# Rotary half-swap copies in the latent-attention phase: issuing queue moved from ScalarE to GpSimd

A Trainium2 kernel in raw Bass, reviewed for correctness before it was run.

## The reference

~~~python
import math
import jax, jax.numpy as jnp
from jax import lax
import numpy as np
D_MODEL = 2048
BATCH = 1
SEQ = 256
DEPTH = 2
N_EVEN = (DEPTH + 1) // 2
N_ODD = DEPTH // 2
EPS = 1e-6
ROPE_BASE = 10000.0
S5_WIDTH = 512
S5_GROUP = 16
S5_GROUPS = S5_WIDTH // S5_GROUP
S5_STATE = 64
RET_HEADS = 6
RET_HEAD_DIM = 256
RET_WIDTH = RET_HEADS * RET_HEAD_DIM
RET_CHUNK = 128
EVEN_IN = S5_WIDTH + 4 * RET_WIDTH
MLA_HEADS = 16
MLA_NOPE = 128
MLA_ROPE = 64
MLA_V = 128
MLA_Q_RANK = 512
MLA_KV_RANK = 512
MLA_DOWN = MLA_Q_RANK + MLA_KV_RANK + MLA_ROPE
ATTN_BLOCK = 128
D_FF = 5632
CONV_WIDTH = 3
kernel_name = "hybrid_s5_retention_mla_convffn"
def rms_norm(x, g):
    xf = x.astype(jnp.float32)
    y = xf * lax.rsqrt(jnp.mean(xf * xf, axis=-1, keepdims=True) + EPS)
    return (y * g.astype(jnp.float32)).astype(x.dtype)
def rope_tables(n, dim):
    inv = ROPE_BASE ** (-jnp.arange(0, dim, 2, dtype=jnp.float32) / dim)
    ang = jnp.arange(n, dtype=jnp.float32)[:, None] * inv[None, :]
    return jnp.cos(ang), jnp.sin(ang)
def apply_rope(x, cos, sin):
    x1, x2 = jnp.split(x, 2, axis=-1)
    return jnp.concatenate([x1 * cos - x2 * sin, x2 * cos + x1 * sin], axis=-1).astype(x.dtype)
def _ssm_combine(e1, e2):
    a1r, a1i, b1r, b1i = e1
    a2r, a2i, b2r, b2i = e2
    return (a2r * a1r - a2i * a1i,
            a2r * a1i + a2i * a1r,
            a2r * b1r - a2i * b1i + b2r,
            a2r * b1i + a2i * b1r + b2i)
def s5_mixer(u, lam_re, lam_im, log_dt, b_re, b_im, c_re, c_im, d_skip, glu_w, glu_b):
    f32 = jnp.float32
    bsz, s, _ = u.shape
    lr, li = lam_re.astype(f32), lam_im.astype(f32)
    dt = jnp.exp(log_dt.astype(f32))[:, None]
    mag = jnp.exp(lr * dt)
    ab_re, ab_im = mag * jnp.cos(li * dt), mag * jnp.sin(li * dt)
    den = lr * lr + li * li
    nr, ni = ab_re - 1.0, ab_im
    f_re = (nr * lr + ni * li) / den
    f_im = (ni * lr - nr * li) / den
    br, bi = b_re.astype(f32), b_im.astype(f32)
    bb_re = f_re[..., None] * br - f_im[..., None] * bi
    bb_im = f_re[..., None] * bi + f_im[..., None] * br
    uf = u.astype(f32)
    ug = uf.reshape(bsz, s, S5_GROUPS, S5_GROUP)
    bu_re = jnp.einsum('bsgh,gph->sbgp', ug, bb_re)
    bu_im = jnp.einsum('bsgh,gph->sbgp', ug, bb_im)
    a_re = jnp.broadcast_to(ab_re[None, None], bu_re.shape)
    a_im = jnp.broadcast_to(ab_im[None, None], bu_im.shape)
    _, _, x_re, x_im = lax.associative_scan(_ssm_combine, (a_re, a_im, bu_re, bu_im), axis=0)
    y = (jnp.einsum('sbgp,ghp->bsgh', x_re, c_re.astype(f32))
         - jnp.einsum('sbgp,ghp->bsgh', x_im, c_im.astype(f32)))
    y = y.reshape(bsz, s, S5_WIDTH) + d_skip.astype(f32) * uf
    y = jax.nn.gelu(y)
    y = y * jax.nn.sigmoid(y @ glu_w.astype(f32) + glu_b.astype(f32))
    return y.astype(u.dtype)
def retention(q, k, v, gamma_log):
    bsz, s, h, dk = q.shape
    dv = v.shape[-1]
    c = RET_CHUNK
    n = s // c
    idx = jnp.arange(c, dtype=jnp.float32)
    diff = idx[:, None] - idx[None, :]
    lg = gamma_log[:, None, None]
    dmask = jnp.where(diff[None] >= 0, jnp.exp(jnp.maximum(diff[None], 0.0) * lg), 0.0)
    xi = jnp.exp((idx[None, :] + 1.0) * gamma_log[:, None])
    zeta = jnp.exp((c - 1.0 - idx[None, :]) * gamma_log[:, None])
    g_chunk = jnp.exp(c * gamma_log)
    def to_chunks(t):
        return t.reshape(bsz, n, c, h, t.shape[-1]).transpose(1, 0, 3, 2, 4)
    def step(r, qkv):
        qc, kc, vc = qkv
        inner = jnp.einsum('bhid,bhjd->bhij', qc, kc) * dmask
        o = (jnp.einsum('bhij,bhjd->bhid', inner, vc)
             + jnp.einsum('bhid,bhde->bhie', qc * xi[None, :, :, None], r))
        r = r * g_chunk[None, :, None, None] + jnp.einsum('bhjd,bhje->bhde', kc * zeta[None, :, :, None], vc)
        return r, o
    r0 = jnp.zeros((bsz, h, dk, dv), jnp.float32)
    _, o = lax.scan(step, r0, (to_chunks(q), to_chunks(k), to_chunks(v)))
    return o.transpose(1, 0, 3, 2, 4).reshape(bsz, s, h, dv)
def even_mixer(hn, w_in, lam_re, lam_im, log_dt, b_re, b_im, c_re, c_im, d_skip, glu_w, glu_b,
               ret_norm, w_out, cos, sin, gamma_log):
    bsz, s, _ = hn.shape
    f32 = jnp.float32
    proj = hn @ w_in
    u, q, k, v, g = jnp.split(proj, [S5_WIDTH, S5_WIDTH + RET_WIDTH, S5_WIDTH + 2 * RET_WIDTH,
                                     S5_WIDTH + 3 * RET_WIDTH], axis=-1)
    y_s5 = s5_mixer(u, lam_re, lam_im, log_dt, b_re, b_im, c_re, c_im, d_skip, glu_w, glu_b)
    q = apply_rope(q.astype(f32).reshape(bsz, s, RET_HEADS, RET_HEAD_DIM), cos[:, None], sin[:, None])
    k = apply_rope(k.astype(f32).reshape(bsz, s, RET_HEADS, RET_HEAD_DIM), cos[:, None], sin[:, None])
    k = k * (RET_HEAD_DIM ** -0.5)
    v = v.astype(f32).reshape(bsz, s, RET_HEADS, RET_HEAD_DIM)
    o = retention(q, k, v, gamma_log)
    o = o * lax.rsqrt(jnp.mean(o * o, axis=-1, keepdims=True) + EPS)
    o = o * ret_norm.astype(f32).reshape(RET_HEADS, RET_HEAD_DIM)
    y_ret = (jax.nn.silu(g.astype(f32)) * o.reshape(bsz, s, RET_WIDTH)).astype(hn.dtype)
    return jnp.concatenate([y_s5, y_ret], axis=-1) @ w_out
def mla_mixer(hn, w_down, q_norm, w_uq, kv_norm, w_ukv, w_out, cos, sin):
    bsz, s, _ = hn.shape
    c = hn @ w_down
    cq, ckv, kr = jnp.split(c, [MLA_Q_RANK, MLA_Q_RANK + MLA_KV_RANK], axis=-1)
    q = (rms_norm(cq, q_norm) @ w_uq).reshape(bsz, s, MLA_HEADS, MLA_NOPE + MLA_ROPE)
    qn = q[..., :MLA_NOPE]
    qr = apply_rope(q[..., MLA_NOPE:], cos[:, None], sin[:, None])
    kr = apply_rope(kr, cos, sin)
    kv = (rms_norm(ckv, kv_norm) @ w_ukv).reshape(bsz, s, MLA_HEADS, MLA_NOPE + MLA_V)
    kn, v = kv[..., :MLA_NOPE], kv[..., MLA_NOPE:]
    scale = (MLA_NOPE + MLA_ROPE) ** -0.5
    outs = []
    for blk in range(s // ATTN_BLOCK):
        s0, s1 = blk * ATTN_BLOCK, (blk + 1) * ATTN_BLOCK
        sc = (jnp.einsum('bqhd,bkhd->bhqk', qn[:, s0:s1], kn[:, :s1])
              + jnp.einsum('bqhr,bkr->bhqk', qr[:, s0:s1], kr[:, :s1])).astype(jnp.float32) * scale
        mask = jnp.arange(s0, s1)[:, None] >= jnp.arange(s1)[None, :]
        sc = jnp.where(mask, sc, -1e30)
        p = jax.nn.softmax(sc, axis=-1).astype(v.dtype)
        outs.append(jnp.einsum('bhqk,bkhd->bqhd', p, v[:, :s1]))
    o = jnp.concatenate(outs, axis=1).reshape(bsz, s, MLA_HEADS * MLA_V)
    return o @ w_out
def conv_ffn(hn, w_up, conv_w, conv_b, w_down):
    a = hn @ w_up
    ap = jnp.pad(a, ((0, 0), (CONV_WIDTH - 1, 0), (0, 0)))
    a = ap[:, :-2] * conv_w[0] + ap[:, 1:-1] * conv_w[1] + ap[:, 2:] * conv_w[2] + conv_b
    gate, val = jnp.split(a, 2, axis=-1)
    return (jax.nn.silu(gate) * val) @ w_down
def setup_inputs(seed: int = 0) -> dict:
    key = jax.random.key(seed)
    ks = jax.random.split(key, 32)
    f32 = jnp.float32
    def nrm(k, shape, std):
        return std * jax.random.normal(k, shape, f32)
    E, O, L = N_EVEN, N_ODD, DEPTH
    G, P, H = S5_GROUPS, S5_STATE, S5_GROUP
    lam_im = jnp.broadcast_to(jnp.pi * jnp.arange(P, dtype=f32), (E, G, P))
    return {
        "x": nrm(ks[0], (BATCH, SEQ, D_MODEL), 1.0),
        "ln_mix_even": 1.0 + nrm(ks[1], (E, D_MODEL), 0.02),
        "w_in_even": nrm(ks[2], (E, D_MODEL, EVEN_IN), D_MODEL ** -0.5),
        "s5_lambda_re": -0.5 + nrm(ks[3], (E, G, P), 0.01),
        "s5_lambda_im": lam_im + 0.0,
        "s5_log_dt": jax.random.uniform(ks[4], (E, G), f32, math.log(1e-3), math.log(1e-1)),
        "s5_b_re": nrm(ks[5], (E, G, P, H), (1.0 / math.sqrt(H)) / math.sqrt(2.0)),
        "s5_b_im": nrm(ks[6], (E, G, P, H), (1.0 / math.sqrt(H)) / math.sqrt(2.0)),
        "s5_c_re": nrm(ks[7], (E, G, H, P), (1.0 / math.sqrt(P)) / math.sqrt(2.0)),
        "s5_c_im": nrm(ks[8], (E, G, H, P), (1.0 / math.sqrt(P)) / math.sqrt(2.0)),
        "s5_d": nrm(ks[9], (E, S5_WIDTH), 1.0),
        "s5_glu_w": nrm(ks[10], (E, S5_WIDTH, S5_WIDTH), S5_WIDTH ** -0.5),
        "s5_glu_b": nrm(ks[11], (E, S5_WIDTH), 0.01),
        "ret_norm": 1.0 + nrm(ks[12], (E, RET_WIDTH), 0.02),
        "w_out_even": nrm(ks[13], (E, D_MODEL, D_MODEL), D_MODEL ** -0.5),
        "ln_mix_odd": 1.0 + nrm(ks[14], (O, D_MODEL), 0.02),
        "mla_w_down": nrm(ks[15], (O, D_MODEL, MLA_DOWN), D_MODEL ** -0.5),
        "mla_q_norm": 1.0 + nrm(ks[16], (O, MLA_Q_RANK), 0.02),
        "mla_w_uq": nrm(ks[17], (O, MLA_Q_RANK, MLA_HEADS * (MLA_NOPE + MLA_ROPE)), MLA_Q_RANK ** -0.5),
        "mla_kv_norm": 1.0 + nrm(ks[18], (O, MLA_KV_RANK), 0.02),
        "mla_w_ukv": nrm(ks[19], (O, MLA_KV_RANK, MLA_HEADS * (MLA_NOPE + MLA_V)), MLA_KV_RANK ** -0.5),
        "w_out_odd": nrm(ks[20], (O, MLA_HEADS * MLA_V, D_MODEL), (MLA_HEADS * MLA_V) ** -0.5),
        "ln_ffn": 1.0 + nrm(ks[21], (L, D_MODEL), 0.02),
        "ffn_w_up": nrm(ks[22], (L, D_MODEL, 2 * D_FF), D_MODEL ** -0.5),
        "ffn_conv_w": nrm(ks[23], (L, CONV_WIDTH, 2 * D_FF), CONV_WIDTH ** -0.5),
        "ffn_conv_b": nrm(ks[24], (L, 2 * D_FF), 0.01),
        "ffn_w_down": nrm(ks[25], (L, D_FF, D_MODEL), D_FF ** -0.5),
        "ln_final": 1.0 + nrm(ks[26], (D_MODEL,), 0.02),
    }
def reference(x, ln_mix_even, w_in_even, s5_lambda_re, s5_lambda_im, s5_log_dt, s5_b_re, s5_b_im,
              s5_c_re, s5_c_im, s5_d, s5_glu_w, s5_glu_b, ret_norm, w_out_even, ln_mix_odd,
              mla_w_down, mla_q_norm, mla_w_uq, mla_kv_norm, mla_w_ukv, w_out_odd, ln_ffn,
              ffn_w_up, ffn_conv_w, ffn_conv_b, ffn_w_down, ln_final):
    s = x.shape[1]
    ret_cos, ret_sin = rope_tables(s, RET_HEAD_DIM)
    mla_cos, mla_sin = rope_tables(s, MLA_ROPE)
    gamma_log = jnp.log(1.0 - 2.0 ** (-5.0 - jnp.arange(RET_HEADS, dtype=jnp.float32)))
    h = x
    for layer in range(DEPTH):
        i = layer // 2
        if layer % 2 == 0:
            h = h + even_mixer(rms_norm(h, ln_mix_even[i]), w_in_even[i], s5_lambda_re[i], s5_lambda_im[i],
                               s5_log_dt[i], s5_b_re[i], s5_b_im[i], s5_c_re[i], s5_c_im[i], s5_d[i],
                               s5_glu_w[i], s5_glu_b[i], ret_norm[i], w_out_even[i],
                               ret_cos, ret_sin, gamma_log)
        else:
            h = h + mla_mixer(rms_norm(h, ln_mix_odd[i]), mla_w_down[i], mla_q_norm[i], mla_w_uq[i],
                              mla_kv_norm[i], mla_w_ukv[i], w_out_odd[i], mla_cos, mla_sin)
        h = h + conv_ffn(rms_norm(h, ln_ffn[layer]), ffn_w_up[layer], ffn_conv_w[layer],
                         ffn_conv_b[layer], ffn_w_down[layer])
    return rms_norm(h, ln_final)
_drawn_inputs = setup_inputs
def setup_inputs(seed=0):
    import zlib
    import numpy as np
    out = dict(_drawn_inputs(seed))
    spreads = {}
    factors = {'s5_lambda_re': 64.0,
     's5_lambda_im': 43.856,
     's5_log_dt': 44.336,
     's5_b_re': 62.912,
     's5_b_im': 61.504,
     's5_c_re': 61.64,
     's5_c_im': 61.688,
     's5_glu_b': 8.0,
     'ret_norm': 5.074,
     'ln_mix_odd': 8.0,
     'mla_q_norm': 8.0,
     'mla_kv_norm': 8.0,
     'ln_ffn': 2.873,
     'ffn_conv_b': 5.871,
     'ln_final': 8.421}
    for name, (base, spread) in spreads.items():
        noise = np.random.default_rng([zlib.crc32(name.encode()), seed]).standard_normal(out[name].shape)
        drawn = base * np.exp(spread * noise) if base else spread * noise
        out[name] = __import__('jax').numpy.asarray(drawn.astype(out[name].dtype))
    for name, factor in factors.items():
        out[name] = (out[name] * factor).astype(out[name].dtype)
    return out
~~~

## The kernel before

This version passed the check below.

Parts that the change does not touch are left out, as marked.

~~~python
import math
from contextlib import ExitStack
import numpy as np
import concourse.bass as bass
from concourse import mybir
P = 128
T = 256
D = 2048
KD = D // P
S5W, S5G, S5H, S5P = 512, 32, 16, 64
RH, RD = 6, 256
MH, MN, MR, MV = 16, 128, 64, 128
RANK = 512
KR = RANK // P
DFF = 5632
FS = DFF // 256
GS = FS // 2
GK = 2 * GS
EPS = 1e-6
BU = (7, 4, 7, 5)
MAGIC = 12582912.0
SLOTS = 4
VEC = {}
# ... lines 24 to 28 left out
NVEC = _c
IN_P0, IN_E0 = 0, 0
OE_P0, OE_E0 = IN_P0 + 104, IN_E0 + 26
UPP, DNP = 8 * GS, 8 * 8
F0_P0, F0_E0 = OE_P0 + 32, OE_E0 + 8
MD_P0, MD_E0 = F0_P0 + 2 * (UPP + DNP), F0_E0 + 2 * (2 * GS + 8)
MP_P0 = MD_P0 + 18
OO_P0, OO_E0 = MP_P0 + 32, MD_E0 + 5
F1_P0, F1_E0 = OO_P0 + 32, OO_E0 + 8
END_P = F1_P0 + 2 * (UPP + DNP)
def at(c, s=0, r=None):
    return c if r is None else r * s + c
def build(nc, A, out):
    fp32, f32r, i32 = mybir.dt.float32, mybir.dt.float32r, mybir.dt.int32
    ALU, ACT, AX = mybir.AluOpType, mybir.ActivationFunctionType, mybir.AxisListType
# ... lines 44 to 46 left out
    with ctx:
        def sb(name, shape, dt=fp32, c=ctx):
            return c.enter_context(nc.sbuf_tensor(name, shape, dt))
        def sem(name):
            return ctx.enter_context(nc.semaphore(name))
        H = sb("H", [P, KD, T])
        XS = sb("XS", [P, KD, 2 * T], f32r)
# ... lines 54 to 68 left out
        YE = sb("YE", [P, 12, 2 * T], f32r, even)
        s5o = ExitStack()
        E = sb("E", [P, 2, 2, 2, T], fp32, s5o)
# ... lines 72 to 82 left out
        S = sb("S", [P, 3, 2, 2, T], fp32, even)
# ... lines 84 to 88 left out
        U = sb("U", [P, KR, T], fp32, even)
        BT = sb("BT", [P, KR, 2, P], fp32, even)
# ... lines 91 to 109 left out
        YO = sb("YO", [P, KD, 2 * T], f32r, odd)
        CS = sb("CS", [P, 2 * KR, 2 * T], f32r, odd)
# ... lines 112 to 115 left out
        QS = sb("QS", [P, T], fp32, odd)
        rct = sb("rct", [P, 4], fp32, odd)
        QN = sb("QN", [P, 2, T], fp32, odd)
        KN = sb("KN", [P, 2, T], fp32, odd)
        QX = sb("QX", [P, T], fp32, odd)
        QRp = sb("QRp", [P, T], fp32, odd)
        KX = sb("KX", [P, T], fp32, odd)
# ... lines 123 to 131 left out
        PT = Cf[:, 10 * P:16 * P].rearrange("p (h n) -> p h n", h=2)
        ffn = ExitStack()
        YF = sb("YF", [P, GK, 2 * T], f32r, ffn)
# ... lines 135 to 141 left out
        XF = sb("XF", [P, KD, T], fp32, ffn)
        ffn.close()
        rnb = rn[:, :].unsqueeze(1).broadcast_to([P, 2, T])
        FINAL_DVE = 5
        PS = ctx.enter_context(nc.psum_tensor("PS", [P, 8, 512], fp32))
# ... lines 147 to 150 left out
        piece_done = sem("piece_done")
        bank_free = sem("bank_free")
        x_in = [sem(f"x_in{i}") for i in range(4)]
        small_in = sem("small_in")
# ... lines 155 to 172 left out
        def _(sp):
# ... lines 174 to 177 left out
            def stream(name, p0, units, n, base=0):
                u0, w = p0 // 2, A[name]
                turns = units // 4
                with sp.Fori(0, turns) as r:
                    for i in range(4):
                        load(u0 + i, 4, r, w[ds(r * 4 + (base + i), 1), :, :].rearrange("a p n -> p (a n)"), n)
# ... lines 184 to 190 left out
            for i in range(4):
# ... lines 192 to 195 left out
                else:
                    load(i, 0, None, A["w_in"][i, :, :], 2048)
            with sp.Fori(0, 12) as r:
                for i in range(4):
                    load(4 + i, 4, r, A["w_in"][ds(r * 4 + (4 + i), 1), :, :].rearrange("a p n -> p (a n)"), 2048)
# ... lines 201 to 207 left out
            load(u0 + 3, 0, None, A["w_ukv"][1, :, :], 2048)
            with sp.Fori(0, 3) as r:
                for i in range(2):
                    load(u0 + 2 * i + 4, 4, r, A["w_uq"][ds(r * 2 + (i + 2), 1), :, :].rearrange("a p n -> p (a n)"), 1536)
# ... lines 212 to 276 left out
        cl_ready = sem("cl_ready")
        sw_done = sem("sw_done")
        kb_free = sem("kb_free")
        v2_ready = sem("v2_ready")
        kr_ready = sem("kr_ready")
        qx_ready = sem("qx_ready")
        qr_ready = sem("qr_ready")
        sc_done = sem("sc_done")
        sc_read = sem("sc_read")
# ... lines 286 to 299 left out
        def _(act):
# ... lines 301 to 349 left out
            def even_head(r, h0, s5, glu=False):
                p0, e0 = 8 + 16 * h0, 2 + 4 * h0
                H_ = lambda c, s: at(c + s * h0, s, r)
                S_ = lambda c, s: at(c + s * (h0 - 1), s, r)
# ... lines 354 to 366 left out
                def stage():
                    if h0 == 1:
                        act.wait_ge(bank_free, 2)
                        act.wait_ge(bt_ready, 2)
                    else:
# ... lines 372 to 422 left out
                act.wait_ge(piece_done, at(p0 + 12, 16, r))
                act.wait_ge(bank_free, at(e0 + 2, 4, r))
                act.activation(Vr[:, 0, :], PS[:, pair(e0 + 2), 0:T], ACT.Copy, scale=rtok[:, 0:1])
                act.activation(Vr[:, 1, :], PS[:, pair(e0 + 2) + 1, 0:T], ACT.Copy, scale=rtok[:, 1:2]).then_inc(bank_free, 1)
                if h0 == 0:
                    act.wait_ge(bt_psum, 8)
# ... lines 429 to 449 left out
            def root_and_gate(r, g):
                act.wait_ge(ovar_ready, at(g + 1, 1, r))
                act.activation(nwt[:, 1, :], nwt[:, 0, :], ACT.Sqrt).then_inc(osd_ready, 1)
                act.wait_ge(bank_free, at(6 + 4 * g, 4, r))
                act.activation(kq[:, :, :], Gr[:, :, :], ACT.Silu).then_inc(gs_ready, 1)
            def round_y(r, g):
# ... lines 456 to 459 left out
            even_head(None, 1, True)
            with act.Fori(0, 2) as r:
                even_head(r, 2, True)
            even_head(None, 4, True)
# ... lines 464 to 466 left out
            def out_projection(n, p0):
                with act.Fori(0, 3) as r:
                    for i in range(2):
                        splits(p0 + 4 * i + 4, 8, r)
# ... lines 471 to 476 left out
            def feed_forward(layer, n, p0, e0):
                for half in range(2):
                    p = p0 + half * (UPP + DNP)
                    e = e0 + half * (2 * GS + 8)
                    s0 = (2 * layer + half) * GS
                    def up(r, j0, kinds, first, last=False):
                        q = p + 8 * j0
                        if first:
                            first_step(n, q + 4)
                        else:
                            splits(q + 4, 8, r)
                        splits(q + 8, 8, r, kinds)
                        act.wait_ge(cws_ready, at(s0 + j0 + 1, 1, r))
                        act.wait_ge(bank_free, at(e + 2 * j0 + 2, 2, r))
                        for t in range(2):
                            ins = act.activation(cvo[:, 1, t, :], apad[:, 1, t, 2:T + 2], ACT.Identity,
                                                 bias=cws[:, 4 * t + 11:4 * t + 12], scale=cws[:, 4 * t + 10:4 * t + 11])
                        ins.then_inc(vc_ready, 1)
                        if last:
                            split(q + 12, 0, None, "down")
                        act.wait_ge(cv_ready, at(s0 + j0 + 1, 1, r))
                        if s0 + j0:
                            act.wait_ge(hid_ready, at(s0 + j0, 1, r))
                        act.activation(sg[:, :, :], cvo[:, 0, :, :], ACT.Silu).then_inc(silu_ready, 1)
                        if last:
                            split(q + 13, 0, None, "down")
                        act.wait_ge(hid_ready, at(s0 + j0 + 1, 1, r))
                        if r is None:
                            dh = YF[:, 2 * j0:2 * j0 + 2, 0:T]
                        else:
                            dh = YF[:, ds(r * 2 + 2 * j0, 2), 0:T]
                        act.activation(dh, hid[:, :, :], ACT.Copy).then_inc(hh_ready, 1)
                    up(None, 0, ("std",) * 4, half == 0)
                    with act.Fori(0, GS - 2) as r:
                        up(r, 1, ("std",) * 4, False)
                    up(None, GS - 1, ("down",) * 4, False, True)
                    q = p + UPP
                    splits(q + 6, kinds=("down",) * 6)
                    if half == 1 and n < 3:
                        round_x(n + 1, 0)
                    with act.Fori(0, 3) as r:
                        for i in (1, 2):
                            splits(q + 8 * i + 4, 16, r, ("down",) * 8)
                            if half == 1 and n < 3:
                                round_x(n + 1, i, 2, r)
                    splits(q + 60, kinds=("down",) * 4)
                    if half == 0:
                        splits(q + 64)
                    elif n < 3:
                        splits(q + 64, kinds=("std",) * 3)
                        round_x(n + 1, 7)
                        split(q + 67, 0, None)
            out_projection(1, OE_P0)
            act.wait_ge(piece_done, F0_P0)
            act.wait_ge(bank_free, F0_E0)
            act.dma_start(cw[:, :, :], A["conv"][0, :, :, :]).then_inc(conv_in, 16)
            feed_forward(0, 1, F0_P0, F0_E0)
            act.wait_ge(piece_done, MD_P0)
            act.wait_ge(bank_free, MD_E0)
            act.dma_start(caus[:, :], A["caus"]).then_inc(odd_loads, 16)
            act.dma_start(mcos[:, :], A["mcos"]).then_inc(odd_loads, 16)
            act.dma_start(msin[:, :], A["msin"]).then_inc(odd_loads, 16)
            def csquare(j):
                act.wait_ge(bank_free, MD_E0 + (2 + j if j else 1))
                if j >= 2:
                    act.wait_ge(csum_done, j - 1)
                act.activation(txn[:, j % 2, :, :], C8[:, 2 * j:2 * j + 2, :], ACT.Square).then_inc(csq_ready, 1)
            def croot(w):
                n = (T, 2)[w]
                act.wait_ge(cvar_ready, w + 1)
                act.activation(nwt[:, 1, 0:n], nwt[:, 0, 0:n], ACT.Sqrt).then_inc(csd_ready, 1)
            def swap_halves(x):
                for i in range(4):
                    act.dma_start(QS[32 * i:32 * i + 32, :], x[32 * (i ^ 1):32 * (i ^ 1) + 32, :]).then_inc(sw_done, 16)
            def round_c(j):
                act.wait_ge(ct_ready, j + 1)
                act.activation(CS[:, 2 * j:2 * j + 2, 0:T], cn[:, j % 2, :, :], ACT.Copy).then_inc(ch_ready, 1)
            q = MD_P0
            splits(q + 4, kinds=("std",) * 2)
            root(2)
            splits(q + 6)
            csquare(0)
            splits(q + 10)
            csquare(1)
            act.wait_ge(bank_free, MD_E0 + 2)
            swap_halves(KX)
            splits(q + 14, kinds=("std",) * 3)
            croot(0)
            split(q + 17, 0, None)
            csquare(2)
            split(q + 18, 0, None)
            round_c(0)
            round_c(1)
            split(q + 19, 0, None)
            round_c(2)
            split(q + 20, 0, None, "uq")
            csquare(3)
            round_c(3)
            split(q + 21, 0, None, "uq")
            def exponentials(r, c0):
                for h in range(2):
                    act.wait_ge(mx_ready, at(2 * c0 + h + 1, 4, r))
                    act.activation(Sc[:, h, 0:P], Sc[:, h, 0:P], ACT.Exp, bias=st8[:, h, 0:1],
                                   accum_out=st8[:, h, 2:3])
                    act.activation(Sc[:, h, P:3 * P], Sc[:, h, P:3 * P], ACT.Exp, bias=st8[:, h, 1:2],
                                   accum_out=st8[:, h, 3:4]).then_inc(ex_ready, 1)
            def attended(r, c0):
                for h in range(2):
                    act.wait_ge(pt_done, at(2 * c0 + h + 1, 4, r))
                    act.activation(PT[:, h, :], PS[:, 6 + h, 0:3 * P], ACT.Copy).then_inc(pt_ready, 1)
                act.wait_ge(at_done, at(c0 + 1, 2, r))
                dy = YO[:, 2 * c0:2 * c0 + 2, 0:T] if r is None else YO[:, ds(r * 4 + 2 * c0, 2), 0:T]
                act.activation(dy, PS[:, 3, :].rearrange("p (a t) -> p a t", a=2), ACT.Copy).then_inc(ah_ready, 1)
            def keys(r, c0):
                if c0:
                    act.wait_ge(sc_done, at(2 * c0, 4, r))
                act.activation(KN[:, :, :], PS[:, 3:5, 0:T], ACT.Copy).then_inc(kb_free, 1)
            def query_rope(r, c0):
                act.wait_ge(qr_ready, at(c0 + 1, 2, r))
                act.activation(QX[:, :], PS[:, 2, 0:T], ACT.Copy).then_inc(qx_ready, 1)
                act.wait_ge(qx_ready, at(c0 + 1, 2, r))
                swap_halves(QX)
            def copy_values():
                act.activation(V2[:, :, :], PS[:, 5, :].rearrange("p (a t) -> p a t", a=2),
                               ACT.Copy).then_inc(v2_ready, 1)
            def pair_body(r, c0, last=False):
                p0 = MP_P0 + 4 * c0
                splits(p0 + 2, 8, r, ("std",) * 2)
                act.wait_ge(piece_done, at(p0 + 2, 8, r))
                query_rope(r, c0)
                exponentials(r, c0 - 1)
                splits(p0 + 4, 8, r, ("std", "std") if last else ("uq", "uq"))
                act.wait_ge(piece_done, at(p0 + 4, 8, r))
                keys(r, c0)
                attended(r, c0 - 1)
                copy_values()
            act.wait_ge(piece_done, MP_P0 + 2)
            keys(None, 0)
            copy_values()
            croot(1)
            splits(MP_P0 + 4, kinds=("uq", "uq"))
            act.wait_ge(piece_done, MP_P0 + 4)
            query_rope(None, 0)
            pair_body(None, 1)
            with act.Fori(0, 2) as r:
                pair_body(r, 2)
                pair_body(r, 3)
            pair_body(None, 6)
            pair_body(None, 7, True)
            splits(OO_P0 + 2, kinds=("std",) * 2)
            exponentials(None, 7)
            attended(None, 7)
            out_projection(3, OO_P0)
            act.wait_ge(piece_done, F1_P0)
            act.wait_ge(bank_free, F1_E0)
            act.dma_start(cw[:, :, :], A["conv"][1, :, :, :]).then_inc(conv_in, 16)
            feed_forward(1, 3, F1_P0, F1_E0)
            act.wait_ge(bank_free, F1_E0 + 2 * (2 * GS + 8))
            act.activation(lot, H[:, 14:16, :], ACT.Square).then_inc(last_sq, 1)
            act.wait_ge(var_ready, 5)
            act.activation(nwt[:, 1, 0:2], nwt[:, 0, 0:2], ACT.Sqrt).then_inc(sd_ready, 1)
            act.wait_ge(fin_norm, 2)
            act.activation(rn[:, :], PS[:, 6, 0:T], ACT.Copy).then_inc(rn_ready, 1)
            for k in range(8):
                j = (0, 5, 1, 2, 6, 3, 4, 7)[k]
                if j < FINAL_DVE:
                    act.wait_ge(fin_ready, j + 1)
                else:
                    act.wait_ge(fin_pool, j - FINAL_DVE + 1)
                act.dma_start(out[:, 2 * j:2 * j + 2, :], H[:, 2 * j:2 * j + 2, :]).then_inc(stored, 16)
            act.wait_ge(stored, 16 * 8)
        @block.vector
        def _(dve):
            V = nc.vector
            def split(p, s, r, kind="std"):
                u = p // 2
                off, n = geometry(kind, p)
                dve.wait_ge(hi_ready, at(p + 1, s, r))
                V.tensor_tensor(lo[:, p % SLOTS, 0:n], raw[:, u % SLOTS, off:off + n], f(hi[:, p % SLOTS, 0:n]),
                                ALU.subtract).then_inc(lo_ready, 1)
            def splits(p, s=0, r=None, kinds=("std",) * 4):
                for i, k in enumerate(kinds):
                    split(p + i, s, r, k)
            def add_residual(p_end, e, sp_, se, r, j0, n=None):
                dve.wait_ge(piece_done, at(p_end, sp_, r))
                b = pair(e)
                h = H[:, 2 * j0:2 * j0 + 2, :] if r is None else H[:, ds(r * 4 + 2 * j0, 2), :]
                V.tensor_tensor(h, h, PS[:, b:b + 2, 0:T], ALU.add).then_inc(bank_free, 1)
                if n == 4:
                    dve.drain()
                    for t in range(2):
                        c = VEC["g_fin"] + 2 * j0 + t
# ... lines 669 to 691 left out
            def scale_banks(d, p_end, e, sp_=0, r=None):
                dve.wait_ge(piece_done, at(p_end, sp_, r))
                b = pair(e)
                V.tensor_tensor(d, PS[:, b:b + 2, 0:T], rn2, ALU.mult).then_inc(bank_free, 1)
            def inv_rms(psum, width, var_sem, sd_sem, count, out_=rn[:, :], tmp=nwt[:, 2, :]):
                V.tensor_scalar(nwt[:, 0, :], psum, 1.0 / width, EPS, ALU.mult, ALU.add).then_inc(var_sem, 1)
# ... lines 698 to 830 left out
            def even_head(r, h0, s5, glu=False):
                p0, e0 = 8 + 16 * h0, 2 + 4 * h0
                H_ = lambda c, s: at(c + s * h0, s, r)
                S_ = lambda c, s: at(c + s * (h0 - 1), s, r)
                def rotate(d, p_end, e):
# ... lines 836 to 840 left out
                    V.tensor_tensor(rb, PS[:, b:b + 2, 0:T], sinR[:, :].unsqueeze(1).broadcast_to([P, 2, T]),
                                    ALU.mult).then_inc(bank_free, 1)
                    dve.drain()
                    V.tensor_tensor(d[:, 0, :], ra[:, 0], rb[:, 1], ALU.subtract)
# ... lines 845 to 922 left out
            even_head(None, 1, True)
            with dve.Fori(0, 2) as r:
                even_head(r, 2, True)
            even_head(None, 4, True)
# ... lines 927 to 931 left out
            def out_projection(n, p0, e0):
                with dve.Fori(0, 3) as r:
                    for i in range(2):
                        splits(p0 + 4 * i + 4, 8, r)
# ... lines 936 to 941 left out
            def feed_forward(layer, n, p0, e0):
                for half in range(2):
# ... lines 944 to 977 left out
                    up(None, 0, ("std",) * 4, half == 0)
                    with dve.Fori(0, GS - 2) as r:
                        up(r, 1, ("std",) * 4, False)
                    up(None, GS - 1, ("down",) * 4, False, True)
# ... lines 982 to 985 left out
                    add_residual(q + 8, ed, 0, 0, None, 0, m)
                    with dve.Fori(0, 3) as r:
                        for i in (1, 2):
                            splits(q + 8 * i + 4, 16, r, ("down",) * 8)
# ... lines 990 to 1023 left out
            def rotary(dst_, x, swapped):
                dve.drain()
                V.tensor_tensor(rt[:, 0, :], x, mcos[:, :], ALU.mult)
                dve.wait_ge(sw_done, swapped)
                V.tensor_tensor(rt[:, 1, :], QS[:, :], msin[:, :], ALU.mult)
                dve.drain()
                for d, rows in dst_:
                    ins = V.tensor_tensor(d[rows, :], rt[rows, 0, :], rt[rows, 1, :], ALU.add)
                ins.then_inc(qr_ready, 1)
            def c_banks(j):
                scale_banks(C8[:, 2 * j:2 * j + 2, :], MD_P0 + (6 + 4 * j if j else 4), MD_E0 + (1 + j if j else 0))
            q = MD_P0
            splits(q + 4, kinds=("std",) * 2)
# ... lines 1037 to 1039 left out
            dve.wait_ge(piece_done, q + 6)
            V.tensor_tensor(KX[:, :], PS[:, pair(MD_E0 + 1), 0:T], rn[:, :], ALU.mult).then_inc(bank_free, 1)
            splits(q + 10)
            c_banks(1)
# ... lines 1044 to 1056 left out
            dve.wait_ge(odd_loads, 48)
            rotary([(KRz[:, 0, :], upper), (KRz[:, 1, :], lower)], KX[:, :], 64)
            dve.drain()
            c_pair(2)
# ... lines 1061 to 1091 left out
            def queries(r, c0):
                dve.wait_ge(qx_ready, at(c0 + 1, 2, r))
                V.tensor_copy(QN[:, :, :], PS[:, 0:2, 0:T]).then_inc(qn_ready, 1)
            def pair_body(r, c0, last=False):
# ... lines 1096 to 1100 left out
                splits(p0 + 4, 8, r, ("std", "std") if last else ("uq", "uq"))
                rotary([(QRp, slice(0, P))], QX[:, :], at(64 * (c0 + 2), 128, r))
                attended_low(r, c0 - 1)
            cnorm(1)
            splits(MP_P0 + 4, kinds=("uq", "uq"))
            queries(None, 0)
            rotary([(QRp, slice(0, P))], QX[:, :], 128)
            pair_body(None, 1)
            with dve.Fori(0, 2) as r:
                pair_body(r, 2)
                pair_body(r, 3)
# ... lines 1112 to 1129 left out
        def _(pool):
            G = nc.gpsimd
            def sum_squares(n, e, pairs=KD // 2):
                pool.wait_ge(sum_done, n)
                pool.drain()
                G.memset(acc[:, :, :], 0.0)
                with pool.Fori(0, pairs) as r:
                    pool.drain()
                    pool.wait_ge(bank_free, r + (e + 1))
                    h = H[:, ds(r * 2, 2), :]
                    G.tensor_tensor(sq[:, :, :], h, h, ALU.mult)
# ... lines 1141 to 1219 left out
                    pool.wait_ge(prod_ready, at(6 * h0 + 3 * k + j + 1, 6, r))
                    G.tensor_tensor(e[:, 0, :, n:2 * n], g1[:, 0, :, 0:n], g2[:, 1, :, 0:n], ALU.subtract)
                    G.tensor_tensor(e[:, 1, :, n:2 * n], g1[:, 1, :, 0:n], g2[:, 0, :, 0:n], ALU.add).then_inc(comb_done, 1)
            def rotate_in(k, h0, r):
                m = 4 * h0 + 2 * k
                pool.drain()
                pool.wait_ge(bu_copied, at(m + 2, 4, r))
                if m:
                    pool.wait_ge(c_done, at(m // 2, 2, r))
                G.tensor_copy(magst[:, :], mag[:, m:m + 2] if r is None else mag[:, ds(r * 4 + m, 2)])
                e = E[:, k]
                G.tensor_tensor(sT1, sB, e[:, 0:1].broadcast_to([P, 2, 2, T]), ALU.mult)
                G.tensor_tensor(sT2, sB, e[:, 1:2].broadcast_to([P, 2, 2, T]), ALU.mult)
                pool.drain()
                G.tensor_tensor(sB[:, 0], sT1[:, 0], sT2[:, 1], ALU.add)
                G.tensor_tensor(sB[:, 1], sT1[:, 1], sT2[:, 0], ALU.subtract).then_inc(w_ready, 1)
            def s5_chunk(h0, r):
                phasors(0, h0, r)
                rotate_in(0, h0, r)
                pool.wait_ge(cst_in, at(16 * h0 + 16, 16, r))
                G.tensor_tensor(Cst[:, :, 2, :], Cst[:, :, 0, :], minus[:, 0:1].unsqueeze(2).broadcast_to([P, 4, 32]),
                                ALU.mult)
                G.tensor_tensor(Cst[:, :, 1, :], Cst[:, :, 1, :], minus[:, 0:1].unsqueeze(2).broadcast_to([P, 4, 32]),
                                ALU.mult).then_inc(cneg_ready, 1)
                phasors(1, h0, r)
                rotate_in(1, h0, r)
            G.memset(minus[:, :], -1.0)
            pool.wait_ge(small_in, 16)
            s5_magnitude()
            s5_powers()
            first_phasors()
            s5_chunk(0, None)
            with pool.Fori(0, 3) as r:
                s5_chunk(1, r)
            def feed_forward(layer, n, e0):
                for half in range(2):
                    e = e0 + half * (2 * GS + 8)
                    s0 = (2 * layer + half) * GS
                    if half == 0:
                        pool.wait_ge(conv_in, 16 * (layer + 1))
                        pool.wait_ge(rn_ready, layer + 1)
                    def convolve(r, j0):
                        s = GS * half + j0
                        if s0 + j0:
                            pool.wait_ge(hid_ready, at(s0 + j0, 1, r))
                        src = cw[:, s, :] if r is None else cw[:, ds(r + s, 1), :].rearrange("p a c -> p (a c)")
                        G.tensor_copy(cws[:, :], src).then_inc(cws_ready, 1)
                        pool.drain()
                        pool.wait_ge(bank_free, at(e + 2 * j0 + 1, 2, r))
                        w = lambda i: cws[:, 0:8].rearrange("p (t c) -> p t c", t=2)[:, :, i:i + 1].broadcast_to([P, 2, T])
                        for i in (1, 0):
                            G.tensor_tensor(ctmp[:, i, :, :], apad[:, 0, :, i:T + i], w(i), ALU.mult)
                        for t in range(2):
                            G.tensor_scalar(cvo[:, 0, t, :], apad[:, 0, t, 2:T + 2], cws[:, 4 * t + 2:4 * t + 3],
                                            cws[:, 4 * t + 3:4 * t + 4], ALU.mult, ALU.add)
                        pool.drain()
                        G.tensor_tensor(cvo[:, 0], cvo[:, 0], ctmp[:, 1], ALU.add)
                        pool.drain()
                        G.tensor_tensor(cvo[:, 0], cvo[:, 0], ctmp[:, 0], ALU.add).then_inc(cv_ready, 1)
                    if s0 == 0:
                        convolve(None, 0)
                        with pool.Fori(0, GS - 1) as r:
                            convolve(r, 1)
                    else:
                        with pool.Fori(0, GS) as r:
                            convolve(r, 0)
                sum_squares(n, e0 + 4 * GS + 8, 8 if n < 4 else 7)
            sum_squares(1, OE_E0)
            feed_forward(0, 2, F0_E0)
            sum_squares(3, OO_E0)
            feed_forward(1, 4, F1_E0)
            pool.wait_ge(rn_ready, 3)
            for j in range(FINAL_DVE, 8):
                G.tensor_tensor(H[:, 2 * j:2 * j + 2, :], XF[:, 2 * j:2 * j + 2, :], rnb, ALU.mult).then_inc(fin_pool, 1)
        @block.tensor
        def _(pe):
            mm = nc.tensor.matmul
            def tile(p, k, n, c, width=256):
                o = k * width + c
                return hi[:, p % SLOTS, o:o + P], lo[:, p % SLOTS, o:o + P]
            def by_high(bank, wh, x, first):
                mm(PS[:, bank, 0:T], wh, x[:, 0:T], start=first, stop=False)
                mm(PS[:, bank, 0:T], wh, x[:, T:2 * T], start=False, stop=False)
            def by_low(bank, wl, x, last):
                return mm(PS[:, bank, 0:T], wl, x[:, 0:T], start=False, stop=last)
            def piece(p, s, r):
                pe.wait_ge(lo_ready, at(p + 1, s, r))
            def std_piece(p, i, bank, mov, s=0, r=None, nk=4, pieces=4):
                pe.wait_ge(hi_ready, at(p + 1, s, r))
                for ft in range(2):
                    for k in range(nk):
                        kk = i * nk + k
                        wh, _ = tile(p, k, nk, ft * P)
                        by_high(bank + ft, wh, mov(kk), kk == 0)
                piece(p, s, r)
                for ft in range(2):
                    for k in range(nk):
                        _, wl = tile(p, k, nk, ft * P)
                        ins = by_low(bank + ft, wl, mov(i * nk + k), i == pieces - 1 and k == nk - 1)
                ins.then_inc(piece_done, 1)
            def step(p, e, mov, s=0, se=0, r=None, before=None, after=None):
                if e >= 2:
                    pe.wait_ge(bank_free, at(e - 1, se, r))
                for i in range(4):
                    if before:
                        before(i)
                    std_piece(p + i, i, pair(e), mov, s, r)
                    if after:
                        after(i)
            XSk = lambda k: XS[:, k, :]
            def norm_sum(n):
                pe.wait_ge(ssq_ready, n)
                mm(PS[:, 7, 0:T], ones[:, :], acc[:, 0, :], start=True, stop=False)
                mm(PS[:, 7, 0:T], ones[:, :], acc[:, 1, :], start=False, stop=True).then_inc(sum_done, 1)
            def final_norm():
                pe.wait_ge(ssq_ready, 4)
                for tt in range(2):
                    for t in range(4):
                        if tt == 0 and t == 2:
                            pe.wait_ge(last_sq, 1)
                        ins = mm(PS[:, 7, tt:tt + 1], sums[:, t, tt * P:(tt + 1) * P], ones[:, 0:1], start=t == 0, stop=t == 3)
                ins.then_inc(sum_done, 1)
                pe.wait_ge(diag_ready, 1)
                for bank, o in ((7, T), (6, 0)):
                    for tt in range(2):
                        ins = mm(PS[:, bank, o + tt * P:o + (tt + 1) * P], ones[:, :], rdiag[:, tt, :], start=True, stop=True)
                    ins.then_inc(fin_norm, 1)
            def x_squares(c):
                pe.wait_ge(sq_ready, c + 1)
                for k in range(4):
                    ins = mm(PS[:, 7, 0:T], ones[:, :], (sT1, sT2)[c % 2][:, k // 2, k % 2, :], start=c == 0 and k == 0,
                             stop=c == 3 and k == 3)
                ins.then_inc(sq_added if c < 3 else sum_done, 1)
            def x_split(n):
                return lambda i: pe.wait_ge(xl_ready, 8 * n + 2 * i + 2)
            pe.wait_ge(ones_set, 1)
            for p in range(8):
                if p % 2 == 0:
                    x_split(0)(p // 2)
                std_piece(p, p // 2, pair(p % 2), XSk)
                for c in {1: (0,), 3: (1,), 4: (2, 3)}.get(p, ()):
                    x_squares(c)
            pe.wait_ge(small_in, 32)
            pe.wait_ge(bank_free, 1)
            for t in range(2):
                ins = mm(PS[:, 7, T + t:T + t + 1], rn[:, t * P:(t + 1) * P], ident[:, 0:1], start=True, stop=True)
# ... lines 1366 to 1376 left out
            def even_head(r, h0, s5, glu=False):
                p0, e0 = 8 + 16 * h0, 2 + 4 * h0
                H_ = lambda c, s: at(c + s * h0, s, r)
                S_ = lambda c, s: at(c + s * (h0 - 1), s, r)
# ... lines 1381 to 1419 left out
                step(p0 + 4, e0 + 1, XSk, 16, 4, r, after=after_q)
                pe.wait_ge(bank_free, at(e0 + 1, 4, r))
                b = pair(e0 + 2)
                for i in range(4):
# ... lines 1424 to 1452 left out
                def after_g(i):
                    if i == 1:
                        pe.wait_ge(pm_ready, H_(1, 1))
                        pe.wait_ge(bank_free, at(e0 + 3, 4, r))
                        if h0:
                            pe.wait_ge(yt_ready, H_(0, 1))
# ... lines 1459 to 1472 left out
            even_head(None, 1, True)
            with pe.Fori(0, 2) as r:
                even_head(r, 2, True)
            even_head(None, 4, True)
# ... lines 1477 to 1479 left out
            def out_projection(p0, e0, mov, before):
                step(p0, e0, mov, before=before)
                step(p0 + 4, e0 + 1, mov)
                with pe.Fori(0, 3) as r:
                    for i in range(2, 4):
                        step(p0 + 4 * i, e0 + i, mov, 8, 2, r)
            def feed_forward(layer, n, p0, e0):
                for half in range(2):
# ... lines 1488 to 1494 left out
                    step(p + 4, e + 1, XSk)
                    with pe.Fori(0, GS // 2) as r:
                        for j in range(4):
                            step(p + 8 + 4 * j, e + 2 + j, XSk, 16, 4, r)
                    q, ed = p + UPP, e + 2 * GS
                    def down(i0, r):
                        pe.wait_ge(bank_free, at(ed + i0 - 1, 2, r))
                        for i in range(8):
                            pc = q + 8 * i0 + i
# ... lines 1504 to 1517 left out
                    down(1, None)
                    with pe.Fori(0, 3) as r:
                        down(2, r)
                        down(3, r)
# ... lines 1522 to 1529 left out
            def c_squares(j):
# ... lines 1531 to 1534 left out
                ins.then_inc(csum_done, 1)
            step(q, MD_E0, XSk, before=x_split(2), after=lambda i: norm_sum(2) if i == 2 else None)
            for i in range(2):
                pc = q + 4 + i
                piece(pc, 0, None)
                if i == 0:
                    pe.wait_ge(bank_free, MD_E0)
                for k in range(8):
                    by_high(pair(MD_E0 + 1), hi[:, pc % SLOTS, k * P:(k + 1) * P], XS[:, 8 * i + k, :], 8 * i + k == 0)
                for k in range(8):
                    ins = by_low(pair(MD_E0 + 1), lo[:, pc % SLOTS, k * P:(k + 1) * P], XS[:, 8 * i + k, :], 8 * i + k == KD - 1)
                ins.then_inc(piece_done, 1)
            def query_squares():
# ... lines 1548 to 1553 left out
                ins.then_inc(csum_done, 1)
            step(q + 6, MD_E0 + 2, XSk, after=lambda i: c_squares(0) if i == 2 else None)
            step(q + 10, MD_E0 + 3, XSk, after=lambda i: c_squares(1) if i == 2 else None)
            step(q + 14, MD_E0 + 4, XSk)
            def queries(p0, c0, r):
                if c0:
                    pe.wait_ge(lo_ready, at(p0 + 2, 8, r))
                    pe.wait_ge(qn_ready, at(c0, 2, r))
                    pe.wait_ge(qx_ready, at(c0, 2, r))
                else:
                    pe.wait_ge(lo_ready, p0 + 4)
                    pe.wait_ge(bank_free, MD_E0 + 5)
                    pe.wait_ge(cl_ready, 4)
                for b in range(3):
# ... lines 1568 to 1576 left out
            def keys_values(p0, c0, r):
                if c0 == 0:
                    pe.wait_ge(lo_ready, p0 + 2)
                    pe.wait_ge(cl_ready, 2)
                    pe.wait_ge(bank_free, MD_E0 + 4)
                else:
                    pe.wait_ge(lo_ready, at(p0 + 4, 8, r))
# ... lines 1584 to 1602 left out
            def scores(c0, r):
                pe.wait_ge(kb_free, at(c0 + 1, 2, r))
                pe.wait_ge(qr_ready, at(c0 + 2, 2, r))
                for h in range(2):
                    if c0:
# ... lines 1608 to 1636 left out
            pair_body(None, 1)
            with pe.Fori(0, 2) as r:
                pair_body(r, 2)
                pair_body(r, 3)
# ... lines 1641 to 1671 left out
def kernel(**inputs):
# ... lines 1673 to 1726 left out
    A = {k: nc.dram_tensor("in_" + k, v.shape, mybir.dt.from_np(v.dtype), kind="ExternalInput").ap()
         for k, v in data.items()}
    out = nc.dram_tensor("out", (P, KD, T), mybir.dt.float32, kind="ExternalOutput").ap()
# ... lines 1730 to 1734 left out
~~~

## The change

The rotary embedding in the MLA layer needs a copy of its operand with 32-row halves exchanged, made by four SBUF-to-SBUF DMAs into `QS`. The change takes these DMAs, and the wait on `qx_ready` before them, off the busy ScalarE program. GpSimd issues them instead: one swap of `KX`, then one swap of `QX` for each of the eight head pairs. GpSimd waits on `bank_free`, `qr_ready` and `qx_ready` for the source data and for `QS` to be free, and `sw_done` counts completions as before.

~~~diff
--- before.py
+++ after.py
@@ -544,11 +544,8 @@
             def croot(w):
                 n = (T, 2)[w]
                 act.wait_ge(cvar_ready, w + 1)
                 act.activation(nwt[:, 1, 0:n], nwt[:, 0, 0:n], ACT.Sqrt).then_inc(csd_ready, 1)
-            def swap_halves(x):
-                for i in range(4):
-                    act.dma_start(QS[32 * i:32 * i + 32, :], x[32 * (i ^ 1):32 * (i ^ 1) + 32, :]).then_inc(sw_done, 16)
             def round_c(j):
                 act.wait_ge(ct_ready, j + 1)
                 act.activation(CS[:, 2 * j:2 * j + 2, 0:T], cn[:, j % 2, :, :], ACT.Copy).then_inc(ch_ready, 1)
             q = MD_P0
@@ -557,10 +554,8 @@
             splits(q + 6)
             csquare(0)
             splits(q + 10)
             csquare(1)
-            act.wait_ge(bank_free, MD_E0 + 2)
-            swap_halves(KX)
             splits(q + 14, kinds=("std",) * 3)
             croot(0)
             split(q + 17, 0, None)
             csquare(2)
@@ -593,10 +588,8 @@
                 act.activation(KN[:, :, :], PS[:, 3:5, 0:T], ACT.Copy).then_inc(kb_free, 1)
             def query_rope(r, c0):
                 act.wait_ge(qr_ready, at(c0 + 1, 2, r))
                 act.activation(QX[:, :], PS[:, 2, 0:T], ACT.Copy).then_inc(qx_ready, 1)
-                act.wait_ge(qx_ready, at(c0 + 1, 2, r))
-                swap_halves(QX)
             def copy_values():
                 act.activation(V2[:, :, :], PS[:, 5, :].rearrange("p (a t) -> p a t", a=2),
                                ACT.Copy).then_inc(v2_ready, 1)
             def pair_body(r, c0, last=False):
@@ -1286,8 +1279,22 @@
                 sum_squares(n, e0 + 4 * GS + 8, 8 if n < 4 else 7)
             sum_squares(1, OE_E0)
             feed_forward(0, 2, F0_E0)
             sum_squares(3, OO_E0)
+            def swap_halves(x):
+                for i in range(4):
+                    pool.dma_start(QS[32 * i:32 * i + 32, :], x[32 * (i ^ 1):32 * (i ^ 1) + 32, :]).then_inc(sw_done, 16)
+            pool.wait_ge(bank_free, MD_E0 + 2)
+            swap_halves(KX)
+            pool.wait_ge(qr_ready, 1)
+            pool.wait_ge(qx_ready, 1)
+            swap_halves(QX)
+            pool.wait_ge(qx_ready, 2)
+            swap_halves(QX)
+            with pool.Fori(0, 3) as r:
+                for c in (2, 3):
+                    pool.wait_ge(qx_ready, at(c + 1, 2, r))
+                    swap_halves(QX)
             feed_forward(1, 4, F1_E0)
             pool.wait_ge(rn_ready, 3)
             for j in range(FINAL_DVE, 8):
                 G.tensor_tensor(H[:, 2 * j:2 * j + 2, :], XF[:, 2 * j:2 * j + 2, :], rnb, ALU.mult).then_inc(fin_pool, 1)
~~~

## The check

The check is the build for the chip, then a run in the instruction-level simulator with its race detector on. The run must end, and the outputs must be finite and agree with the reference within bounds. The ways it can end:

A. it passes
B. a data race: two accesses to the same memory (SBUF, PSUM or DRAM) that nothing orders, a PSUM bank conflict among them
C. a semaphore race: a wait that different increments can meet, or an increment or clear that is not ordered with a wait and can change what the wait sees
D. deadlock or hang: instructions wait on each other for ever, whether the build finds the cycle, the simulator stops, or the run times out
E. NaN or inf turns up in an output or on the way
F. wrong values: finite, but they differ from the reference by more than the check allows
G. a read of memory that was never written or still holds another tile's data, or an access out of bounds
H. the build refuses the kernel: no space, an operand or instruction that the hardware rules do not allow, or a check of the builder such as low-precision accumulation
I. the chip stops the program with an error

## The review, before the run

**Where the swaps stand in GpSimd's program (least trusted).** An engine runs its waits in program order, so the position of the new block matters as much as its own waits. The Pool order is now `sum_squares(1, OE_E0)`, `feed_forward(0, 2, F0_E0)`, `sum_squares(3, OO_E0)`, the swaps, then `feed_forward(1, 4, F1_E0)`.

`sum_squares(3, OO_E0)` sums squares of the residual after the odd output projection. It belongs after attention, while the swaps belong inside it.

The numbers:
- `GS` = 11, `OE_E0` = 26 and `F0_E0` = 34. `MD_E0` = 34 + 2·(22 + 8) = 94, and `OO_E0` = `MD_E0 + 5` = 99.
- `pool.wait_ge(sum_done, 3)` can pass. The x norm, `norm_sum(1)` and `norm_sum(2)` supply three increments, the last inside the first MLA down step.
- Trip r = 0 then executes `pool.wait_ge(bank_free, r + (e + 1))`, which is `bank_free >= 100`.
- The MLA down phase frees five banks: `c_banks(0)`, the `KX` scaling and `c_banks(1..3)`. The count stops at 99. The pair phase adds nothing to `bank_free`, since `OO_E0` is only five above `MD_E0`.
- Increment 100 is the first `add_residual` of the odd output projection. Its matmuls contract over all 16 tiles of `YO`, so all eight pairs must have been attended.

What attention needs:
- DVE reaches `rotary([(KRz[:, 0, :], upper), (KRz[:, 1, :], lower)], KX[:, :], 64)` and stops at `dve.wait_ge(sw_done, swapped)` with 64.
- The only increments of `sw_done` in view are the four DMAs of `swap_halves`, all now on Pool behind the wait for 100. The old ScalarE calls are removed.
- With DVE stopped, `c_pair(2)` does not run. ScalarE then has no `ct_ready` of 3 for `round_c(2)`.
- No `qr_ready` arrives, so neither `query_rope` nor `scores` proceeds. The output projection never starts.

The cycle is closed. Pool waits for `bank_free` 100, which needs attention. Attention needs `sw_done` 64, which Pool would issue only after that wait. No other shown line breaks it.

**Counts inside the new block, taken alone.** There is one `KX` swap, two single `QX` swaps and 3 × 2 in the loop, so nine swaps and 9 × 64 on `sw_done`. The eight `query_rope` calls are c0 = 0, 1, then 2 and 3 over two trips, then 6 and 7. `at(c + 1, 2, r)` gives 3 to 8, which matches. The DVE thresholds of 64, 128 and `64 * (c0 + 2)` with step 128 also match.

**`QS` reuse.** The first `QX` swap waits for `qr_ready` 1, after the `KX` rotary has read `QS`. Later ones wait for `qx_ready`. ScalarE raises that only after `qr_ready, at(c0 + 1, 2, r)`, so the previous reader has finished. This ordering is safe.

**`KX` and `QX` as sources.** The `KX` write carries `bank_free` 96, and the new wait is `MD_E0 + 2` = 96. `QX` is covered by `qx_ready`. Its next overwrite is behind `qr_ready`, which follows the `sw_done` wait. This is safe.

**Semaphore races.** All four DMAs of one swap must finish before the count reaches the next multiple of 64, and the next swap starts only after DVE has consumed that count. No mixed increments meet a wait.

**Shapes and legality.** The four copies have the same 32-row slices and fp32 dtype as before. A plain SBUF-to-SBUF DMA from GpSimd is allowed. GpSimd descriptors use an SBUF scratch area, a small build risk because the allocation code is only partly shown.

**Numerics.** The arithmetic is unchanged. No output is produced if the program stops in the MLA phase.

Chances: A 2%, B 1%, C 1%, D 92%, E 0.5%, F 0.5%, G 0.5%, H 2%, I 0.5%.

Forecast: D.

## The result

The version deadlocked.

~~~text
DeadlockException: Deadlock detected!
simulate(): machine quiescent with 42 timeline(s) still parked — deadlock:
  core 0 I-12964: parked on DeviceAcquire { device: Engine { engine: PE, component: WAIT_STAGE }, role: OTHER, parts: DeviceParts { mask: 65535, mode: 0 } }
  core 0 I-12964: parked on SemWait { wait: SyncWait { sync_type: semaphore, id: 176, ant_name: Some("csq_ready"), wait_mode: sem_ge_imm, wait_value: Some(4), wait_reg: None }, receive_overhead_ns: 29 }
  core 0 I-12965: parked on DeviceAcquire { device: Engine { engine: PE, component: WAIT_STAGE }, role: OTHER, parts: DeviceParts { mask: 65535, mode: 0 } }
  core 0 I-12966: parked on DeviceAcquire { device: Engine { engine: PE, component: WAIT_STAGE }, role: OTHER, parts: DeviceParts { mask: 65535, mode: 0 } }
  core 0 I-12967: parked on DeviceAcquire { device: Engine { engine: PE, component: WAIT_STAGE }, role: OTHER, parts: DeviceParts { mask: 65535, mode: 0 } }
  core 0 I-12968: parked on DeviceAcquire { device: Engine { engine: PE, component: WAIT_STAGE }, role: OTHER, parts: DeviceParts { mask: 65535, mode: 0 } }
  core 0 I-12969: parked on DeviceAcquire { device: Engine { engine: PE, component: WAIT_STAGE }, role: OTHER, parts: DeviceParts { mask: 65535, mode: 0 } }
  core 0 I-12970: parked on DeviceAcquire { device: Engine { engine: PE, component: WAIT_STAGE }, role: OTHER, parts: DeviceParts { mask: 65535, mode: 0 } }
  core 0 I-12971: parked on DeviceAcquire { device: Engine { engine: PE, component: WAIT_STAGE }, role: OTHER, parts: DeviceParts { mask: 65535, mode: 0 } }
  core 0 I-12973: parked on DeviceAcquire { device: Engine { engine: PE, component: ISSUE_QUEUE }, role: OTHER, parts: DeviceParts { mask: 65535, mode: 0 } }
  core 0 I-16862: parked on SemWait { wait: SyncWait { sync_type: semaphore, id: 106, ant_name: Some("lo_ready"), wait_mode: sem_ge_reg, wait_value: None, wait_reg: Some("SP_tmp_439") }, receive_overhead_ns: 0 }
  core 0 I-17050: parked on SemWait { wait: SyncWait { sync_type: semaphore, id: 108, ant_name: Some("bank_free"), wait_mode: sem_ge_reg, wait_value: None, wait_reg: Some("Pool_tmp_6562") }, receive_overhead_ns: 8 }
  core 0 I-2326: parked on SemWait { wait: SyncWait { sync_type: semaphore, id: 180, ant_name: Some("ct_ready"), wait_mode: sem_ge_imm, wait_value: Some(3), wait_reg: None }, receive_overhead_ns: 8 }
  core 0 I-2328: parked on DeviceAcquire { device: Engine { engine: Activation, component: WAIT_STAGE }, role: OTHER, parts: DeviceParts { mask: 65535, mode: 0 } }
[cut]
~~~

## The repair

A later version passed the same check. Against the failing version:

~~~diff
--- before.py
+++ after.py
@@ -1273,33 +1273,28 @@
                         convolve(None, 0)
                         with pool.Fori(0, GS - 1) as r:
                             convolve(r, 1)
                     else:
                         with pool.Fori(0, GS) as r:
                             convolve(r, 0)
                 sum_squares(n, e0 + 4 * GS + 8, 8 if n < 4 else 7)
             sum_squares(1, OE_E0)
             feed_forward(0, 2, F0_E0)
-            sum_squares(3, OO_E0)
             def swap_halves(x):
                 for i in range(4):
                     pool.dma_start(QS[32 * i:32 * i + 32, :], x[32 * (i ^ 1):32 * (i ^ 1) + 32, :]).then_inc(sw_done, 16)
             pool.wait_ge(bank_free, MD_E0 + 2)
             swap_halves(KX)
             pool.wait_ge(qr_ready, 1)
-            pool.wait_ge(qx_ready, 1)
-            swap_halves(QX)
-            pool.wait_ge(qx_ready, 2)
-            swap_halves(QX)
-            with pool.Fori(0, 3) as r:
-                for c in (2, 3):
-                    pool.wait_ge(qx_ready, at(c + 1, 2, r))
-                    swap_halves(QX)
+            for c in range(8):
+                pool.wait_ge(qx_ready, c + 1)
+                swap_halves(QX)
+            sum_squares(3, OO_E0)
             feed_forward(1, 4, F1_E0)
             pool.wait_ge(rn_ready, 3)
             for j in range(FINAL_DVE, 8):
                 G.tensor_tensor(H[:, 2 * j:2 * j + 2, :], XF[:, 2 * j:2 * j + 2, :], rnb, ALU.mult).then_inc(fin_pool, 1)
         @block.tensor
         def _(pe):
             mm = nc.tensor.matmul
             def tile(p, k, n, c, width=256):
                 o = k * width + c
~~~

## Which parts matter

Each of these was run through the same check:

- only the part of the repair at lines 1282 to 1282 (from `sum_squares(3, OO_E0)`) of the failing version: deadlocked, as before
- only the part of the repair at lines 1289 to 1296 (from `pool.wait_ge(qx_ready, 1)`) of the failing version: deadlocked, as before

## Why

**The fault.** The new swap block stands in GpSimd's program after `sum_squares(3, OO_E0)`. That call cannot finish until the attention phase has finished, and attention cannot proceed without the swaps. GpSimd runs its program in order, so it never reaches them.

**The numbers.** `GS` is 11 and `F0_E0` is 34, so `MD_E0` is 34 + 2·(22 + 8) = 94 and `OO_E0` is 99. Inside `sum_squares`, trip r = 0 executes `pool.wait_ge(bank_free, r + (e + 1))`, which asks for 100. The MLA down phase owns five `bank_free` numbers, 95 to 99. Number 100 belongs to the first `add_residual` of the odd output projection, which DVE runs.

**Waiter and holder in code order.**
- On Pool, the wait for `bank_free` 100 comes first. `swap_halves(KX)`, which raises `sw_done` to 64, comes later.
- On DVE, the rotary of `KX` comes first and stops at `dve.wait_ge(sw_done, swapped)` with 64. `c_pair(2)` and the residual adds of the odd output projection come later.

Pool therefore waits for an increment that DVE holds behind `sw_done` 64, and DVE waits for an increment that Pool holds behind `bank_free` 100.

**How the message follows.**
- The Pool row is parked on `bank_free` with a register value, as a wait inside `pool.Fori` would be. Its value is not printed.
- ScalarE is parked on `ct_ready` with value 3. That is `round_c(2)`, which executes `act.wait_ge(ct_ready, j + 1)`; DVE stopped before `c_pair(2)`.
- `csquare(3)` stands after `round_c(2)` on ScalarE, so the fourth `csq_ready` never comes. PE is parked on exactly that value.
- SP is parked on `lo_ready`, consistent with weight loading that stopped because the splits stopped.

**What the repair does.** It deletes `sum_squares(3, OO_E0)` above `swap_halves` and puts the same call after the last swap. This is a cure. Pool now issues every swap before it waits for the output projection, and the projection needs all of them anyway, so the moved wait withholds nothing from attention.

**The part runs.** Both parts deadlock alone, and this fits.
- The part at line 1282 only deletes the early call, because the new call belongs to the other part. The line that raises `ssq_ready` is left out of the listing; taking it to stand in `sum_squares`, no third `ssq_ready` comes then. `pool.wait_ge(rn_ready, layer + 1)` in `feed_forward(1, 4, F1_E0)` would wait for a norm that is never produced.
- The part at lines 1289 to 1296 leaves the early call in place, so the original cycle stands.

The deletion and the re-insertion must therefore go together.

**What has nothing to do with it, by count.** The loop over `range(8)` replaces two single swaps and `pool.Fori(0, 3)`. The old thresholds were 1, 2 and then 3 to 8 from `at(c + 1, 2, r)`; the new ones are 1 to 8. Both make eight `QX` swaps. The smallest repair by this reading is to move the one call and keep the loop; not run.

**What the evidence does not settle.** No run keeps the hardware loop with the call moved, so its harmlessness rests on arithmetic. The tool text is cut before any DVE row, so DVE's stop at `sw_done` is inferred from the `ct_ready` row and code order. The messages of the two part runs are not printed, so where each stops is inferred too.

## On a chip

It would hang on a chip as well, because the two waits can never both be met, whatever the timing. The Trainium skill, "Debugging Trainium Hangs", lists an unsatisfiable set of semaphore waits among the usual causes of a kernel hang, and says such an execute ends by timeout, reported as `NRT_TIMEOUT` or status 1204. No chip run is shown.

## The review in hindsight

The forecast and the cause were right. The deciding step was to read the whole Pool program in order and price the call just before the new block: `OO_E0` = 99, so the first wait is for 100, which only the output projection after attention supplies. It also named the ScalarE stop, "no `ct_ready` of 3 for `round_c(2)`", which the tool printed.

One statement is firmer than the code allows: "The count stops at 99". That is the most the down phase can give. At the stall the shown code and the `ct_ready` row prove at least 98, because ScalarE had passed `csquare(2)`, which waits for `MD_E0 + 4`. Whether `c_banks(3)` had run by then is not established. Either value is below 100, so the conclusion does not depend on it.

The review judged the new block's own counts correct when taken alone. The repair keeps the same eight `QX` thresholds and passes, which agrees with that.

## What to carry to other kernels

When work moves from one engine's program to another, check the waits that precede its new place, not only the waits it brings along. Compute the threshold of the preceding wait as a number and find which later phase supplies it; if that phase needs the moved work, the program deadlocks however correct the moved counts are. Where a repair moves a call, a run of the deletion alone or the insertion alone does not test the move.
